# A change to a kernel

A Trainium2 kernel in Tile. Each change is traced through the code before it is run; then its result is given, and at the end why.

## The inputs

From the reference program:

~~~python
D_MODEL = 1024
BATCH = 1
SEQ = 2048
DEPTH = 1
HEAD_DIM = 128
DN_HEADS = D_MODEL // 256
DN_WIDTH = DN_HEADS * HEAD_DIM
CONV_WIDTH = 4
CHUNK = 64
SWA_GROUPS = ((128, 1), (512, 4), (2048, 16))
N_GROUPS = 3
SWA_HEADS = D_MODEL // 256
SWA_WIDTH = SWA_HEADS * HEAD_DIM
ROPE_DIM = HEAD_DIM // 4
ROPE_THETA = 500000.0
N_BRANCHES = 2
EPS = 1e-6
NEG_INF = -1e30
IN_SIZES = (3 * DN_WIDTH, DN_WIDTH, DN_HEADS, DN_HEADS,
            N_GROUPS * SWA_WIDTH, N_GROUPS * SWA_WIDTH, N_GROUPS * SWA_WIDTH, SWA_WIDTH,
            N_BRANCHES * D_MODEL)
IN_COLS = sum(IN_SIZES)
kernel_name = "hybrid_gated_deltanet_dilated_swa_block"
_drawn_inputs = setup_inputs
def setup_inputs(seed: int = 0) -> dict:
    key = jax.random.key(seed)
    ks = jax.random.split(key, 13)
    f32 = jnp.float32
    x = jax.random.normal(ks[0], (BATCH, SEQ, D_MODEL), f32)
    norm_w = 1.0 + 0.02 * jax.random.normal(ks[1], (DEPTH, D_MODEL), f32)
    w_in = jax.random.normal(ks[2], (DEPTH, D_MODEL, IN_COLS), f32) * D_MODEL ** -0.5
    conv_w = jax.random.normal(ks[3], (DEPTH, CONV_WIDTH, 1, 3 * DN_WIDTH), f32) * CONV_WIDTH ** -0.5
    dn_a_log = jnp.log(jax.random.uniform(ks[4], (DEPTH, DN_HEADS), f32, 1.0, 16.0))
    dn_dt_bias = 0.1 * jax.random.normal(ks[5], (DEPTH, DN_HEADS), f32)
    dn_norm_w = 1.0 + 0.02 * jax.random.normal(ks[6], (DEPTH, HEAD_DIM), f32)
    q_norm_w = 1.0 + 0.02 * jax.random.normal(ks[7], (DEPTH, N_GROUPS, HEAD_DIM), f32)
    k_norm_w = 1.0 + 0.02 * jax.random.normal(ks[8], (DEPTH, N_GROUPS, HEAD_DIM), f32)
    w_branch_dn = jax.random.normal(ks[9], (DEPTH, DN_WIDTH, D_MODEL), f32) * DN_WIDTH ** -0.5
    w_branch_swa = jax.random.normal(ks[10], (DEPTH, SWA_WIDTH, D_MODEL), f32) * SWA_WIDTH ** -0.5
    w_out = jax.random.normal(ks[11], (DEPTH, D_MODEL, D_MODEL), f32) * D_MODEL ** -0.5
    return {"x": x, "norm_w": norm_w, "w_in": w_in, "conv_w": conv_w, "dn_a_log": dn_a_log,
            "dn_dt_bias": dn_dt_bias, "dn_norm_w": dn_norm_w, "q_norm_w": q_norm_w, "k_norm_w": k_norm_w,
            "w_branch_dn": w_branch_dn, "w_branch_swa": w_branch_swa, "w_out": w_out}
def setup_inputs(seed=0):
    import zlib
    import numpy as np
    out = dict(_drawn_inputs(seed))
    spreads = {}
    factors = {'norm_w': 5.165,
     'dn_a_log': 3.44,
     'dn_dt_bias': 8.0,
     'dn_norm_w': 8.0,
     'q_norm_w': 8.0,
     'k_norm_w': 8.0}
    for name, (base, spread) in spreads.items():
        noise = np.random.default_rng([zlib.crc32(name.encode()), seed]).standard_normal(out[name].shape)
        drawn = base * np.exp(spread * noise) if base else spread * noise
        out[name] = __import__('jax').numpy.asarray(drawn.astype(out[name].dtype))
    for name, factor in factors.items():
        out[name] = (out[name] * factor).astype(out[name].dtype)
    return out
~~~

## The kernel

This version passes the check below. Parts that the changes do not touch are left out, as marked.

~~~python
import numpy as np
from contextlib import ExitStack
import concourse.bass as bass
from concourse import mybir
F32 = mybir.dt.float32
F32R = mybir.dt.float32r
AF = mybir.ActivationFunctionType
ALU = mybir.AluOpType
PSUM = bass.MemoryType.PSUM
P = 128
T = 2048
D = 1024
KT = D // P
NB = 4
H = 4
G = 3
EPS = 1e-6
NEG = -1e30
SCALE = P ** -0.5
RECW = 704
R_KD, R_KT, R_LO, R_AT, R_QT, R_VS = 0, 128, 256, 320, 448, 576
NIN = 9224
AB_UNIT = (0, 2)
C_DN = 0
C_DNZ = 1536
C_AB = 2048
C_SQ = 2056
C_SK = C_SQ + 1536
C_SV = C_SK + 1536
C_SZ = C_SV + 1536
C_GT = C_SZ + 512
def dr(ap, off, dims):
    return bass.AP(tensor=ap.tensor, offset=ap.offset + off, ap=[list(d) for d in dims])
class Net:
    def __init__(self, ctx, tc, ins, out):
        self.ctx, self.tc, self.nc = ctx, tc, tc.nc
        self.i, self.out = ins, out
    def scratch(self, name, shape):
        return self.tc.dram_tile(shape, F32, name=name)
    def setup(self):
        tc, nc, ctx, i = self.tc, self.nc, self.ctx, self.i
        self.cp = cp = ctx.enter_context(tc.tile_pool(name="const", bufs=1))
        hp = ctx.enter_context(tc.tile_pool(name="hp", bufs=1))
        self.rawp = ctx.enter_context(tc.tile_pool(name="rawp", bufs=3))
        self.ps = ctx.enter_context(tc.tile_pool(name="ps", bufs=2, space=PSUM))
        self.hh = hp.tile([P, NB, KT, 512], F32R, name="hh")
        self.hl = hp.tile([P, NB, KT, 512], F32R, name="hl")
        self.hhf = self.hh.bitcast(F32)
        self.ident = cp.tile([P, P], F32, name="ident")
        self.mhalf = cp.tile([P, 8], F32, name="mhalf")
        nc.vector.memset(self.mhalf, -0.5)
        self.ab = cp.tile([P, 8, 16], F32, name="ab")
# ... lines 53 to 55 left out
        self.gcscr = self.scratch("gcscr", [2 * H * T])
# ... lines 57 to 66 left out
    def split(self, raw, h, l, eng):
        self.nc.scalar.activation(h, raw, AF.Copy)
        eng.tensor_tensor(out=l, in0=raw, in1=h.bitcast(F32), op=ALU.subtract)
    def x_setup(self, xp):
        nc = self.nc
        self.xp = xp
        self.xt, self.xn = {}, {}
        self.x_load(0)
        self.nwb = xp.tile([P, D], F32, name="nwb", bufs=1)
        nc.sync.dma_start(self.nwb, dr(self.i["norm_w"], 0, [[0, P], [1, D]]))
        nc.sync.dma_start(self.ident, self.i["ident"])
        self.x_norm(0)
    def x_load(self, t):
        self.xt[t] = self.xp.tile([P, D], F32, name="xt", bufs=2)
        self.nc.sync.dma_start(self.xt[t], dr(self.i["x"], P * t * D, [[D, P], [1, D]]))
    def x_norm(self, t):
        nc = self.nc
        xt = self.xt.pop(t)
        st = self.xp.tile([P, 2], F32, name="xst", bufs=2)
        xn = self.xn[t] = self.xp.tile([P, D], F32, name="xn", bufs=2)
        nc.scalar.activation(xn, xt, AF.Square, accum_out=st[:, 0:1])
        nc.gpsimd.tensor_scalar(out=st[:, 0:1], in0=st[:, 0:1], scalar1=1.0 / D, scalar2=EPS,
                                op0=ALU.mult, op1=ALU.add)
        nc.gpsimd.tensor_tensor(out=st[:, 1:2], in0=st[:, 0:1], in1=self.mhalf[:, 0:1], op=ALU.pow)
        nc.vector.scalar_tensor_tensor(out=xn, in0=xt, scalar=st[:, 1:2], in1=self.nwb, op0=ALU.mult, op1=ALU.mult)
    def x_trans(self, t):
# ... lines 93 to 95 left out
        for half in range(2):
            pt = self.ps.tile([P, 512], F32, name="mm", bufs=3)
# ... lines 98 to 105 left out
    def swa_setup(self, sp):
        nc, i = self.nc, self.i
        self.sp = sp
        self.mask = sp.tile([P, 384], F32, name="mask", bufs=1)
        self.kq = sp.tile([P, 2, 3, P], F32R, name="kq", bufs=1)
        nc.vector.memset(self.kq[:, :, 0:2, :].bitcast(F32), 0.0)
        self.slot = 0
        self.rope = sp.tile([P, 16, 32], F32, name="rope", bufs=1)
        self.att = []
        self.att_next = 0
    def w384(self, wp, h, g, first=False):
        nc, i = self.nc, self.i
        if h == 0:
            self.wqk = self.sp.tile([P, 2, P], F32, name="wqk", bufs=1)
# ... lines 120 to 122 left out
        wh = wp[0].tile([P, KT, wp[1]], F32R, name="wh")
        wl = wp[0].tile([P, KT, wp[1]], F32R, name="wl")
        yield wh, wl, wqk
        if (h, g) == AB_UNIT:
            raw = self.rawp.tile([P, 4, P], F32, name="raw")[:, 0, 0:KT * 8].rearrange("p (k c) -> p k c", c=8)
            nc.sync.dma_start(raw, dr(i["w_in"], C_AB, [[NIN, P], [P * NIN, KT], [1, 8]]))
            self.split(raw, wh[:, :, 384:], wl[:, :, 384:], nc.gpsimd)
        for k in (0, 4):
            for j, c in enumerate((C_SQ, C_SK, C_SV)):
                raw = self.rawp.tile([P, 4, P], F32, name="raw")
# ... lines 133 to 137 left out
    def s_proj(self, s, ks):
        nc = self.nc
        if s["pr"] is None:
            s["pr"] = self.ps.tile([P, 512], F32, name="mm", bufs=3)
        pr, (wh, wl, _), t = s["pr"], s["w"], s["t"]
        cs = slice((t % 4) * P, (t % 4) * P + P)
        w = 392 if (s["h"], s["g"]) == AB_UNIT else 384
        for k in ks:
            a, b = self.hh[:, t // 4, k, cs], self.hl[:, t // 4, k, cs]
            nc.tensor.matmul(pr[:, :w], a, wh[:, k, :w], start=(k == 0), stop=False)
            nc.tensor.matmul(pr[:, :w], a, wl[:, k, :w], start=False, stop=False)
            nc.tensor.matmul(pr[:, :w], b, wh[:, k, :w], start=False, stop=(k == KT - 1))
    def s_norm(self, s):
        nc, sp, g, t = self.nc, self.sp, s["g"], s["t"]
        pr = s["pr"]
        st = sp.tile([P, 4], F32, name="st", bufs=2)
        if g:
            rec = sp.tile([P, 3, P], F32, name="rec", bufs=2)
            qk, v = rec[:, 0:2, :], rec[:, 2, :]
        else:
            qk = s["qk"] = sp.tile([P, 2, P], F32, name="qk", bufs=3)
            v = s["v"] = sp.tile([P, P], F32, name="v", bufs=6)
# ... lines 160 to 171 left out
        t1 = sp.tile([P, 2, 2, 16], F32, name="t1", bufs=1)
        t2 = sp.tile([P, 2, 2, 16], F32, name="t2", bufs=1)
# ... lines 174 to 183 left out
    def a_load(self, a):
        if a["g"]:
            g, u = a["g"], a["i"]
            off, st = (512 * (u % 4) + u // 4, 4) if g == 1 else (u, 16)
            src = self.rscr[a["h"]][g - 1]
            qk = a["qk"] = self.sp.tile([P, 2, P], F32, name="qk", bufs=3)
            v = a["v"] = self.sp.tile([P, P], F32, name="v", bufs=6)
            self.nc.sync.dma_start(qk.rearrange("p a c -> p (a c)"), dr(src, off * 384, [[st * 384, P], [1, 256]]))
            self.nc.sync.dma_start(v, dr(src, off * 384 + 256, [[st * 384, P], [1, P]]))
        else:
            a["qk"], a["v"] = a["s"]["qk"], a["s"]["v"]
    def a_trans(self, a):
        nc = self.nc
        pt = self.ps.tile([P, 512], F32, name="tp", bufs=2)
        for j in range(2):
            nc.tensor.transpose(pt[:, j * P:(j + 1) * P], a["qk"][:, 1 - j, :], self.ident)
        src = pt[:, :256].rearrange("p (a c) -> p a c", c=P)
        if a["g"] == 2:
            a["kqT"] = self.sp.tile([P, 2, P], F32, name="kqT", bufs=1)
# ... lines 203 to 207 left out
    def a_score(self, a):
        nc, sp, slot = self.nc, self.sp, a["slot"]
        lo, hi = a["span"] = (0, 256) if a["prev"] else (slot * P, slot * P + P)
        sc = self.ps.tile([P, 512], F32, name="sc", bufs=2)
# ... lines 212 to 218 left out
        ol = a["ol"] = sp.tile([P, 130], F32, name="ol", bufs=3)
# ... lines 220 to 223 left out
        p = a["p"] = sp.tile([P, 256], F32, name="p", bufs=2)
        nc.scalar.activation(p[:, lo:hi], sc[:, 256 + lo:256 + hi], AF.Exp, bias=ol[:, 128:129], scale=SCALE,
                             accum_out=ol[:, 129:130])
    def a_ptrans(self, a):
        nc, sp, (lo, hi) = self.nc, self.sp, a["span"]
        pt = self.ps.tile([P, 512], F32, name="tp", bufs=2)
        for c in range(lo, hi, P):
            nc.tensor.transpose(pt[:, c:c + P], a["p"][:, c:c + P], self.ident)
        pT = a["pT"] = sp.tile([P, 256], F32, name="pT", bufs=2)
        nc.scalar.activation(pT[:, lo:hi], pt[:, lo:hi], AF.Copy)
    def a_pv(self, a):
        nc, g, u, slot = self.nc, a["g"], a["i"], a["slot"]
        po = self.ps.tile([P, 512], F32, name="po", bufs=1)
        if a["prev"]:
            nc.tensor.matmul(po[:, :P], a["pT"][:, P - slot * P:256 - slot * P], a["prev"]["v"], start=True, stop=False)
        nc.tensor.matmul(po[:, :P], a["pT"][:, slot * P:slot * P + P], a["v"], start=not a["prev"], stop=True)
        ol = a["ol"]
        nc.vector.tensor_copy(ol[:, :P], po[:, :P])
        row = G * H * 130
        off, st = ((128 * u, 1), (512 * (u % 4) + u // 4, 4), (u, 16))[g]
        nc.sync.dma_start(dr(self.oscr, off * row + (g * H + a["h"]) * 130, [[st * row, P], [1, 130]]), ol)
    def att_add(self, s, step):
        g, h, t = s["g"], s["h"], s["t"]
        if g == 0:
            new = [(t, t > 0, step + 2)]
        elif t < 15:
            return
        else:
            new = [(u, g == 1 and u % 4 > 0, step + 3) for u in range(16)]
        for u, has, ready in new:
            at = max(ready, self.att[-1]["at"] + 1) if self.att else ready
            self.slot = 1 - self.slot
            self.att.append(dict(g=g, h=h, i=u, s=s, at=at, slot=self.slot, prev=self.att[-1] if has else None))
# ... lines 257 to 314 left out
    def att_drain(self):
        while self.att:
            self.att_slots(self.step, 0)
            self.att_slots(self.step, 1)
            self.att_slots(self.step, 2)
            self.step += 1
    def at(self, delay, fn):
        self.ev.append((self.tick + delay, len(self.ev), fn))
    def hook(self):
        self.tick += 1
        while True:
            due = sorted([e for e in self.ev if e[0] <= self.tick], key=lambda e: e[:2])
            if not due:
                return
            self.ev.remove(due[0])
            due[0][2]()
    def att_background(self):
        def go(which):
            if not self.att:
                return
            self.att_slots(self.step, which)
            if which == 2:
                self.step += 1
            self.at(1, lambda: go((which + 1) % 3))
        self.at(1, lambda: go(0))
    def w128(self, c):
        wh = self.wp.tile([P, KT, P], F32R, name="wh1", bufs=2)
        wl = self.wp.tile([P, KT, P], F32R, name="wl1", bufs=2)
        nc = self.nc
        for k in (0, 4):
            raw = self.rawp.tile([P, 4, P], F32, name="raw")
            nc.sync.dma_start(raw, dr(self.i["w_in"], k * P * NIN + c, [[NIN, P], [P * NIN, 4], [1, P]]))
            self.split(raw, wh[:, k:k + 4, :], wl[:, k:k + 4, :], nc.gpsimd)
        return wh, wl
    def cunits(self, units, pre, tail):
        nc = self.nc
        w = self.w128(units[0][0])
        for u, (c, fn) in enumerate(units):
            if u in pre:
                pre[u]()
            wh, wl = w
            for n in range(NB):
                if u + 1 == len(units) and n == 2:
                    tail()
                pr = self.ps.tile([P, 512], F32, name="mm", bufs=3)
                for k in range(KT):
                    a, b = self.hh[:, n, k, :], self.hl[:, n, k, :]
                    nc.tensor.matmul(pr, wh[:, k, :], a, start=(k == 0), stop=False)
                    nc.tensor.matmul(pr, wh[:, k, :], b, start=False, stop=False)
                    nc.tensor.matmul(pr, wl[:, k, :], a, start=False, stop=(k == KT - 1))
                    if k % 2:
                        self.hook()
                fn(n, pr)
                if n == 0 and u + 1 < len(units):
                    w = self.w128(units[u + 1][0])
    def flush(self):
        while self.ev:
            self.hook()
    def dn_setup(self, wp, sm, dp):
        nc, i = self.nc, self.i
        self.wp, self.dp = wp, dp
        self.cw = sm.tile([P, 12, 4], F32, name="cw", bufs=1)
        for j in range(4):
            nc.sync.dma_start(self.cw[:, :, j], dr(i["conv_w"], j * 1536, [[1, P], [P, 12]]))
        self.cmask = sm.tile([P, P], F32, name="cmask", bufs=1)
        nc.sync.dma_start(self.cmask, i["cmask"])
        col = lambda n: sm.tile([P, 64], F32, name=n, bufs=1)
        self.beta, self.ngc, self.nlc, self.egc, self.ek, self.eglb = (
            col(n) for n in ("beta", "ngc", "nlc", "egc", "ek", "eglb"))
        self.nbr, self.ksn, self.vss, self.cq = (col(n) for n in ("nbr", "ksn", "vss", "cq"))
    def ab_math(self):
        nc, i, dp = self.nc, self.i, self.dp
        with self.tc.tile_pool(name="abp", bufs=1) as ap:
            tt = lambda n, w=P: ap.tile([64, w], F32, name=n)
            B, A = tt("B"), tt("A")
            pt = self.ps.tile([P, 512], F32, name="tp", bufs=2)
# ... lines 391 to 397 left out
            V = nc.vector
# ... lines 399 to 402 left out
            nc.scalar.activation(u, y, AF.Abs)
            nc.scalar.activation(u, u, AF.Exp, scale=-1.0)
            V.tensor_scalar(out=s, in0=u, scalar1=2.0, scalar2=None, op0=ALU.add)
            V.reciprocal(s, s)
# ... lines 407 to 420 left out
            V.tensor_copy(s2[:, 1:], gc[:, :P - 1])
            V.tensor_tensor(out=u, in0=gc, in1=s2, op=ALU.subtract)
            V.tensor_tensor(out=e, in0=y, in1=u, op=ALU.subtract)
            V.tensor_tensor(out=u, in0=gc, in1=u, op=ALU.subtract)
            V.tensor_tensor(out=s2, in0=s2, in1=u, op=ALU.subtract)
            V.tensor_tensor(out=e, in0=e, in1=s2, op=ALU.add)
            V.tensor_tensor_scan(out=u, data0=q, data1=e, initial=0.0, op0=ALU.mult, op1=ALU.add)
            nc.sync.dma_start(dr(self.gcscr, 0, [[P, 64], [1, P]]), gc)
            nc.sync.dma_start(dr(self.gcscr, H * T, [[P, 64], [1, P]]), u)
            V.tensor_scalar(out=B, in0=B, scalar1=-80.0, scalar2=None, op0=ALU.max)
            nc.scalar.activation(B, B, AF.Exp, scale=-1.0)
            V.tensor_scalar(out=B, in0=B, scalar1=1.0, scalar2=None, op0=ALU.add)
            V.reciprocal(B, B)
# ... lines 434 to 436 left out
            V.tensor_tensor(out=e1, in0=gc, in1=u, op=ALU.add)
            nc.scalar.activation(e1, e1, AF.Exp)
            V.scalar_tensor_tensor(out=e2, in0=ng, scalar=gc[:, P - 1:P], in1=nl, op0=ALU.add, op1=ALU.add)
            nc.scalar.activation(e2, e2, AF.Exp, bias=u[:, P - 1:P])
            V.tensor_copy(e3, e1[:, 127:128].to_broadcast([64, P]))
            pt = self.ps.tile([P, 512], F32, name="tp", bufs=2)
            id64 = self.ident[:64, :64]
            for j, (src, dst) in enumerate(((B, self.beta), (ng, self.ngc), (e1, self.egc), (e2, self.ek), (nl, self.nlc))):
                nc.tensor.transpose(pt[:, j * 64:(j + 1) * 64], src, id64)
                V.tensor_copy(dst, pt[:, j * 64:(j + 1) * 64])
            nc.tensor.matmul(pt[:, 320:384], e3, id64, start=True, stop=True)
            V.tensor_copy(self.eglb, pt[:, 320:384])
    def conv(self, n, ct, pr, dst):
        nc, dp = self.nc, self.dp
        xr = dp.tile([P, 515], F32, name="xr", bufs=2)
        if n == 0:
            nc.gpsimd.memset(xr[:, 0:3], 0.0)
        else:
            nc.vector.tensor_copy(xr[:, 0:3], self.xr[:, 512:515])
        self.xr = xr
        nc.scalar.activation(xr[:, 3:515], pr, AF.Copy)
        acc = dp.tile([P, 512], F32, name="acc", bufs=2)
        w = self.cw[:, ct, :]
        nc.scalar.activation(acc, pr, AF.Identity, scale=w[:, 3:4])
        for j in (2, 1, 0):
            nc.vector.scalar_tensor_tensor(out=acc, in0=xr[:, j:j + 512], scalar=w[:, j:j + 1], in1=acc,
                                           op0=ALU.mult, op1=ALU.add)
        nc.scalar.activation(dst, acc, AF.Tanh, scale=0.5)
        nc.vector.scalar_tensor_tensor(out=dst, in0=dst, scalar=1.0, in1=acc, op0=ALU.add, op1=ALU.mult)
    def recput(self, n, h, col, width, src, parts=P):
        self.nc.sync.dma_start(dr(self.rec, n * 4 * P * H * RECW + h * RECW + col,
                                  [[H * RECW, parts], [P * H * RECW, 4], [1, width]]), src)
    def k_block(self, h, n, pr):
        nc, dp = self.nc, self.dp
        if n == 0:
            self.kT = dp.tile([P, T], F32, name="kT", bufs=1)
            self.E = dp.tile([P, 16, P], F32, name="E", bufs=1)
        kT, E = self.kT[:, n * 512:(n + 1) * 512], self.E
        self.conv(n, 4 + h, pr, kT)
        self.recput(n, h, R_KT, P, kT.rearrange("p (a c) -> p a c", c=P))
        gcb = dp.tile([P, 2, 4, P], F32, name="gcb", bufs=1)
        nc.sync.dma_start(gcb.rearrange("p a b c -> p a (b c)"),
                          dr(self.gcscr, h * T + n * 512, [[0, P], [H * T, 2], [1, 512]]))
        En = E[:, n * 4:n * 4 + 4, :]
        nc.vector.tensor_tensor(out=gcb[:, 1], in0=gcb[:, 1], in1=self.cmask.unsqueeze(1).to_broadcast([P, 4, P]),
                                op=ALU.add)
        for t in range(4):
            c = h * 16 + n * 4 + t
            nc.vector.scalar_tensor_tensor(out=gcb[:, 0, t], in0=gcb[:, 0, t], scalar=self.ngc[:, c:c + 1],
                                           in1=gcb[:, 1, t], op0=ALU.add, op1=ALU.add)
            nc.scalar.activation(En[:, t, :], gcb[:, 0, t], AF.Exp, bias=self.nlc[:, c:c + 1])
        ss = dp.tile([P, 12], F32, name="ss", bufs=2)
        kd = dp.tile([P, 4, P], F32, name="st4", bufs=2)
        def pe(t0):
            pt = self.ps.tile([P, 512], F32, name="tp", bufs=2)
            for t in (t0, t0 + 1):
                nc.tensor.transpose(pt[:, (t - t0) * P:(t - t0 + 1) * P], kT[:, t * P:(t + 1) * P], self.ident)
            for t in (t0, t0 + 1):
                c = h * 16 + n * 4 + t
                a = pt[:, (t - t0) * P:(t - t0 + 1) * P]
                nc.scalar.activation(kd[:, t, :], a, AF.Square, accum_out=ss[:, t:t + 1])
                nc.scalar.activation(kd[:, t, :], a, AF.Identity, scale=self.ek[:, c:c + 1])
            if t0 == 2:
                fin()
        def fin():
            cs = slice(h * 16 + n * 4, h * 16 + n * 4 + 4)
            self.recput(n, h, R_KD, P, kd)
            G = nc.gpsimd
            G.tensor_scalar(out=ss[:, 0:4], in0=ss[:, 0:4], scalar1=4 * EPS, scalar2=None, op0=ALU.add)
            G.tensor_tensor(out=ss[:, 4:8], in0=ss[:, 0:4], in1=self.mhalf[:, 0:4], op=ALU.pow)
            G.tensor_tensor(out=ss[:, 8:12], in0=ss[:, 4:8], in1=self.beta[:, cs], op=ALU.mult)
            G.tensor_scalar(out=self.vss[:, cs], in0=ss[:, 8:12], scalar1=0.5, scalar2=None, op0=ALU.mult)
            G.tensor_tensor(out=ss[:, 8:12], in0=ss[:, 8:12], in1=ss[:, 4:8], op=ALU.mult)
            G.tensor_scalar(out=self.nbr[:, cs], in0=ss[:, 8:12], scalar1=-1.0, scalar2=None, op0=ALU.mult)
            G.tensor_tensor(out=self.ksn[:, cs], in0=self.nbr[:, cs], in1=self.egc[:, cs], op=ALU.mult)
        self.at(8, lambda: pe(0))
        self.at(9, lambda: pe(2))
    def q_block(self, h, n, pr):
        nc, dp = self.nc, self.dp
        qT = dp.tile([P, 512], F32, name="qT", bufs=2)
        self.conv(n, h, pr, qT)
        self.recput(n, h, R_QT, P, qT.rearrange("p (a c) -> p a c", c=P))
        kT, E = self.kT, self.E
        ss = dp.tile([P, 12], F32, name="ss", bufs=2)
        sq = dp.tile([P, P], F32, name="sq", bufs=1)
        kqh = dp.tile([P, 4, 2, P], F32R, name="kqh", bufs=1)
        kql = dp.tile([P, 4, 2, P], F32R, name="kql", bufs=1)
        la = dp.tile([P, 4, 2, P], F32, name="la", bufs=1)
        kv, qv = (a.rearrange("p (a c) -> p a c", c=P) for a in (kT[:, n * 512:(n + 1) * 512], qT))
        nc.scalar.activation(kqh[:, :, 0, :], kv, AF.Copy)
        nc.gpsimd.tensor_tensor(out=kql[:, :, 0, :], in0=kv, in1=kqh[:, :, 0, :].bitcast(F32), op=ALU.subtract)
        nc.scalar.activation(kqh[:, :, 1, :], qv, AF.Copy)
        nc.vector.tensor_tensor(out=kql[:, :, 1, :], in0=qv, in1=kqh[:, :, 1, :].bitcast(F32), op=ALU.subtract)
        def pe(t0):
            pt = self.ps.tile([P, 512], F32, name="tp", bufs=2)
            pk = self.ps.tile([P, 512], F32, name="sc", bufs=2)
            for t in (t0, t0 + 1):
                b = pk[:, (t - t0) * 256:(t - t0) * 256 + 256]
                rh, rl = (a[:, t].rearrange("p a c -> p (a c)") for a in (kqh, kql))
                nc.tensor.transpose(pt[:, (t - t0) * P:(t - t0 + 1) * P], qT[:, t * P:(t + 1) * P], self.ident)
                nc.tensor.matmul(b, kqh[:, t, 0, :], rh, start=True, stop=False)
                nc.tensor.matmul(b, kqh[:, t, 0, :], rl, start=False, stop=False)
                nc.tensor.matmul(b, kql[:, t, 0, :], rh, start=False, stop=True)
            for t in (t0, t0 + 1):
                nc.scalar.activation(sq, pt[:, (t - t0) * P:(t - t0 + 1) * P], AF.Square, accum_out=ss[:, t:t + 1])
            nc.vector.tensor_tensor(out=la[:, t0:t0 + 2], in0=pk.rearrange("p (a b c) -> p a b c", b=2, c=P),
                                    in1=E[:, n * 4 + t0:n * 4 + t0 + 2, :].unsqueeze(2).to_broadcast([P, 2, 2, P]),
                                    op=ALU.mult)
            if t0 == 2:
                cs = slice(h * 16 + n * 4, h * 16 + n * 4 + 4)
                lt = la[:, :, 0, :]
                self.recput(n, h, R_AT, P, la[:, :, 1, :])
                self.recput(n, h, R_LO, 64, lt[0:64, :, 64:128], 64)
                for s in (0, 1):
                    nc.sync.dma_start(dr(self.lscr, ((h * 16 + n * 4) * 2 + s) * 4096, [[64, 64], [8192, 4], [1, 64]]),
                                      lt[s * 64:(s + 1) * 64, :, s * 64:(s + 1) * 64])
                G = nc.gpsimd
                G.tensor_scalar(out=ss[:, 0:4], in0=ss[:, 0:4], scalar1=4 * EPS, scalar2=None, op0=ALU.add)
                G.tensor_tensor(out=ss[:, 4:8], in0=ss[:, 0:4], in1=self.mhalf[:, 0:4], op=ALU.pow)
                G.tensor_scalar(out=self.cq[:, cs], in0=ss[:, 4:8], scalar1=SCALE, scalar2=None, op0=ALU.mult)
        self.at(8, lambda: pe(0))
        self.at(9, lambda: pe(2))
    def v_block(self, h, n, pr):
        nc, dp = self.nc, self.dp
        vT = dp.tile([P, 512], F32, name="qT", bufs=2)
        self.conv(n, 8 + h, pr, vT)
        vs = dp.tile([P, 4, P], F32, name="st4", bufs=2)
        def pe():
            pt = self.ps.tile([P, 512], F32, name="tp", bufs=2)
            for t in range(4):
                nc.tensor.transpose(pt[:, t * P:(t + 1) * P], vT[:, t * P:(t + 1) * P], self.ident)
            for t in range(4):
                c = h * 16 + n * 4 + t
                nc.scalar.activation(vs[:, t, :], pt[:, t * P:(t + 1) * P], AF.Identity, scale=self.vss[:, c:c + 1])
            self.recput(n, h, R_VS, P, vs)
        self.at(8, pe)
    def nb_out(self):
        nc = self.nc
        pt = self.ps.tile([P, 512], F32, name="tp", bufs=2)
        nc.tensor.transpose(pt[:64, :P], self.nbr, self.ident)
        t = self.dp.tile([64, P], F32, name="nbt", bufs=1)
        nc.vector.tensor_copy(t, pt[:64, :P])
        nc.sync.dma_start(dr(self.nbscr, 0, [[P, 64], [1, P]]), t)
    def inverse(self, ip, done):
        nc = self.nc
        M = ip.tile([P, 64, 64], F32, name="M", bufs=1)
        Z = ip.tile([P, 4096], F32, name="Z", bufs=1)
        nb = ip.tile([P, 64], F32, name="nb", bufs=1)
        nc.sync.dma_start(nb, dr(self.nbscr, 0, [[64, P], [1, 64]]))
        nc.sync.dma_start(Z, dr(self.lscr, 0, [[4096, P], [1, 4096]]))
        V = nc.vector
        V.tensor_tensor(out=M, in0=Z.rearrange("p (j i) -> p i j", i=64), in1=nb.unsqueeze(2).to_broadcast([P, 64, 64]),
                        op=ALU.mult)
        V.memset(M[:, 0, :], 0.0)
        V.memset(M[:, 0, 0:1], 1.0)
        def row(i):
            if i == 64:
                nc.sync.dma_start(dr(self.vscr, 0, [[4096, P], [1, 4096]]), M.rearrange("p c i -> p (c i)"))
                zt = Z.rearrange("p (i c) -> p i c", c=64)
                nc.scalar.activation(zt[:, 0:32, :], M.rearrange("p c i -> p i c")[:, 0:32, :], AF.Copy)
                V.tensor_copy(zt[:, 32:64, :], M.rearrange("p c i -> p i c")[:, 32:64, :])
                nc.sync.dma_start(dr(self.tscr, 0, [[4096, P], [1, 4096]]), Z)
                done()
                return
            pr = Z[:, :i * i].rearrange("p (c j) -> p c j", j=i)
            V.tensor_tensor(out=pr, in0=M[:, 0:i, 0:i], in1=M[:, i, 0:i].unsqueeze(1).to_broadcast([P, i, i]), op=ALU.mult)
            V.memset(M[:, i, :], 0.0)
            V.memset(M[:, i, i:i + 1], 1.0)
            V.tensor_reduce(out=M[:, 0:i, i:i + 1], in_=pr, axis=mybir.AxisListType.X, op=ALU.add)
            self.at(max(1, round((2 * i * i / 960.0 + 0.5) / 1.3)), lambda: row(i + 1))
        self.at(1, lambda: row(1))
    def scan(self, qp, done):
        nc = self.nc
        S = [qp.tile([P, P], F32, name=f"S{h}", bufs=1) for h in range(H)]
        for h in range(H):
            nc.gpsimd.memset(S[h], 0.0)
        vb = [qp.tile([P, H, P], F32, name=f"vb{j}", bufs=1) for j in range(2)]
        lo = [qp.tile([64, H, 64], F32, name=f"lo{j}", bufs=1) for j in range(2)]
        for j in range(2):
            nc.gpsimd.memset(vb[j], 0.0)
        t1 = [qp.tile([64, H, 64], F32, name=f"t1{j}", bufs=1) for j in range(2)]
        rec = {}
        def load(t):
            rec[t] = r = qp.tile([P, H, RECW], F32, name="rec", bufs=2)
            src = lambda col, w: dr(self.rec, t * P * H * RECW + col, [[H * RECW, P], [RECW, H], [1, w]])
            nc.sync.dma_start(r[:, :, 0:256], src(0, 256))
            nc.sync.dma_start(r[:, :, R_AT:RECW], src(R_AT, RECW - R_AT))
            nc.sync.dma_start(lo[t % 2],
                              dr(self.rec, t * P * H * RECW + R_LO, [[H * RECW, 64], [RECW, H], [1, 64]]))
            nc.sync.dma_start(t1[t % 2], dr(self.tscr, t * 2 * 4096, [[64, 64], [32 * 4096, H], [1, 64]]))
            for s in (0, 1):
                nc.sync.dma_start(vb[t % 2][s * 64:(s + 1) * 64, :, s * 64:(s + 1) * 64],
                                  dr(self.vscr, (t * 2 + s) * 4096, [[64, 64], [32 * 4096, H], [1, 64]]))
        def prep(t, half):
# ... lines 631 to 633 left out
            if half == 0:
                pz = self.ps.tile([P, 512], F32, name="sc", bufs=2)
                for h in range(H):
                    nc.tensor.matmul(pz[64:P, h * 64:h * 64 + 64], l[0:64, h, :], t1[t % 2][:, h, :], start=True, stop=True)
                z = self.zs = qp.tile([P, H, 64], F32, name="zs", bufs=1)
# ... lines 639 to 641 left out
            else:
                pz = self.ps.tile([P, 512], F32, name="sc", bufs=2)
# ... lines 644 to 647 left out
        def stage(t, g, st, x):
# ... lines 649 to 652 left out
            if st == 0:
                p1 = self.ps.tile([P, 512], F32, name="sc", bufs=2)
                qs = x["qs"] = qp.tile([P, 256], F32, name="qs", bufs=2)
                rr = x["r"] = qp.tile([P, 256], F32, name="rr", bufs=2)
# ... lines 657 to 665 left out
            elif st == 1:
                p2 = x["p2"] = self.ps.tile([P, 512], F32, name="tp", bufs=2)
                for j, h in enumerate(hs):
                    nc.tensor.matmul(p2[:, sl(j)], vb[t % 2][:, h, :], x["r"][:, sl(j)], start=True, stop=True)
                vn = x["vn"] = qp.tile([P, 256], F32, name="vn", bufs=2)
                nc.scalar.activation(vn, p2[:, :256], AF.Copy)
            elif st == 2:
                p4 = self.ps.tile([P, 512], F32, name="po", bufs=1)
# ... lines 674 to 683 left out
                os = qp.tile([P, 256], F32, name="os", bufs=2)
                ss = qp.tile([P, 8], F32, name="oss", bufs=2)
                for j, h in enumerate(hs):
                    nc.scalar.activation(os[:, sl(j)], o[:, sl(j)], AF.Square, accum_out=ss[:, j:j + 1])
                G = nc.gpsimd
# ... lines 689 to 718 left out
    def z_block(self, i, n, pr):
        nc = self.nc
        t = self.gp.tile([P, 512], F32, name="gt", bufs=2)
        nc.scalar.activation(t, pr, AF.Tanh, scale=0.5)
        nc.vector.scalar_tensor_tensor(out=t, in0=t, scalar=1.0, in1=pr, op0=ALU.add, op1=ALU.mult)
        nc.sync.dma_start(dr(self.zscr, i * P * T + n * 512, [[T, P], [1, 512]]), t)
    def g_block(self, i, n, pr):
        nc = self.nc
        t = self.gp.tile([P, 512], F32, name="gt", bufs=2)
        nc.scalar.activation(t, pr, AF.Tanh, scale=0.5)
        nc.sync.dma_start(dr(self.gscr, i * P * T + n * 512, [[T, P], [1, 512]]), t)
    def fin_setup(self, fp):
        nc, i = self.nc, self.i
        self.fp = fp
        self.dnw = fp.tile([P, 1], F32, name="dnw", bufs=1)
        nc.sync.dma_start(self.dnw, dr(i["dn_norm_w"], 0, [[1, P], [1, 1]]))
        nc.vector.tensor_scalar(out=self.dnw, in0=self.dnw, scalar1=0.5, scalar2=None, op0=ALU.mult)
        half = lambda a, j: a[:, 2 * j:2 * j + 2].rearrange("p n k c -> p (n k c)").rearrange("p (k c) -> p k c", c=D)
        self.wbh, self.wbl = half(self.hh, 0), half(self.hl, 0)
        self.woh, self.wol = half(self.hh, 1), half(self.hl, 1)
    def w_fin(self, which, k0, m):
        nc, i = self.nc, self.i
        raw = self.fp.tile([P, 4, P], F32, name="raw2", bufs=3) if k0 else self.rawp.tile([P, 4, P], F32, name="raw")
        src = (i["w_branch_dn"] if k0 == 0 else i["w_branch_swa"]) if which == 0 else i["w_out"]
        off = 0 if which == 0 else k0 * P * D
        nc.sync.dma_start(raw, dr(src, off + m * P, [[D, P], [P * D, 4], [1, P]]))
        h, l = ((self.wbh, self.wbl), (self.woh, self.wol))[which]
        hv, lv = h[:, k0:k0 + 4, m * P:(m + 1) * P], l[:, k0:k0 + 4, m * P:(m + 1) * P]
        nc.scalar.activation(hv, raw, AF.Copy)
        eng = nc.gpsimd if (k0 and m % 2) else nc.vector
        eng.tensor_tensor(out=lv, in0=raw, in1=hv.bitcast(F32), op=ALU.subtract)
    def combine(self, t):
        nc, fp, V = self.nc, self.fp, self.nc.vector
        oc = fp.tile([P, G, H, 130], F32, name="oc", bufs=1)
        nc.sync.dma_start(oc.rearrange("p g h c -> p (g h c)"), dr(self.oscr, t * P * G * H * 130, [[G * H * 130, P], [1, G * H * 130]]))
        sm = fp.tile([P, 4, 12], F32, name="cs", bufs=1)
# ... lines 755 to 764 left out
        o = fp.tile([P, H, P], F32, name="osw", bufs=2)
# ... lines 766 to 771 left out
    def o_load(self, t, x):
        nc, fp = self.nc, self.fp
        od = fp.tile([P, H, P], F32, name="od", bufs=2)
        nc.sync.dma_start(od.rearrange("p h c -> p (h c)"), dr(self.odn, t * P * 512, [[512, P], [1, 512]]))
        x[t] = (od, self.combine(t))
    def o_prep(self, t, b, x, oh, ol):
        nc, fp = self.nc, self.fp
        z = fp.tile([P, H, P], F32, name="z", bufs=2)
        nc.sync.dma_start(z, dr(self.zscr, b * 4 * P * T + t * P, [[T, P], [P * T, 4], [1, P]]))
        pt = self.ps.tile([P, 512], F32, name="tp", bufs=2)
        for h in range(H):
            nc.tensor.transpose(pt[:, h * P:(h + 1) * P], x[t][b][:, h, :], self.ident)
        nc.vector.scalar_tensor_tensor(out=z, in0=pt.rearrange("p (h c) -> p h c", c=P),
                                       scalar=(0.5 if b else self.dnw), in1=z, op0=ALU.mult, op1=ALU.mult)
        hv, lv = oh[:, b * 4:b * 4 + 4, (t % 2) * P:(t % 2) * P + P], ol[:, b * 4:b * 4 + 4, (t % 2) * P:(t % 2) * P + P]
        nc.scalar.activation(hv, z, AF.Copy)
        nc.gpsimd.tensor_tensor(out=lv, in0=z, in1=hv.bitcast(F32), op=ALU.subtract)
    def fin_y(self, nb, m, oh, ol, mh, ml):
        nc, fp = self.nc, self.fp
        gt = fp.tile([P, 2, 256], F32, name="gt4", bufs=3)
        nc.sync.dma_start(gt, dr(self.gscr, m * P * T + nb * 256, [[T, P], [8 * P * T, 2], [1, 256]]))
        pr = self.ps.tile([P, 512], F32, name="mm", bufs=3)
# ... lines 794 to 806 left out
    def fin_out(self, t, half, mh, ml):
        nc, lp = self.nc, self.lp
        xt = lp.tile([P, 512], F32, name="xo", bufs=2)
        nc.sync.dma_start(xt, dr(self.i["x"], t * P * D + half * 512, [[D, P], [1, 512]]))
        pr = self.ps.tile([P, 512], F32, name="mm", bufs=3)
# ... lines 812 to 818 left out
        ot = lp.tile([P, 512], F32, name="ot", bufs=2)
        nc.vector.scalar_tensor_tensor(out=ot, in0=pr, scalar=0.5, in1=xt, op0=ALU.mult, op1=ALU.add)
        nc.sync.dma_start(dr(self.out, t * P * D + half * 512, [[D, P], [1, 512]]), ot)
    def o_start(self, nb, x, d=0):
        oh = self.fp.tile([P, KT, 256], F32R, name="oh", bufs=1)
        ol = self.fp.tile([P, KT, 256], F32R, name="ol2", bufs=1)
        for j, (t, b) in enumerate(((2 * nb, 0), (2 * nb, 1), (2 * nb + 1, 0), (2 * nb + 1, 1))):
            self.at(d + 2 * j, lambda t=t, b=b: self.o_prep(t, b, x, oh, ol))
        if d == 0:
            self.hook()
        return oh, ol
    def run(self):
        from functools import partial
        tc = self.tc
        tile_ = dict(reuse_waits="tile")
        pool = lambda st, name, side="left": st.enter_context(tc.tile_pool(name=name, bufs=1, side=side, **tile_))
# ... lines 835 to 841 left out
        def get_b():
            if not wpb:
                wpb.append(pool(wst, "wpb"))
            return wpb[0]
        self.swa([(h, g) for g in range(G) for h in range(H)], [lambda: (wpa, 392), lambda: (get_b(), 384)], xst)
        wst.close()
        cst, smst, dst, ist, qst, fst = (ExitStack() for _ in range(6))
        sm = pool(cst, "sm")
        wp = pool(cst, "w1")
        self.gp = pool(cst, "gp")
        self.dn_setup(wp, sm, self.gp)
        self.att_background()
        self.at(2, self.ab_math)
        xo = {}
        def open_dn():
            while self.att:
                self.hook()
            sws.close()
            self.dp = pool(dst, "dp", "right")
        def start_inverse():
            self.nb_out()
            dst.close()
            self.inverse(pool(ist, "ip", "right"), start_scan)
        def start_scan():
            ist.close()
            self.scan(pool(qst, "qp", "right"), start_fin)
        def start_fin():
            qst.close()
            self.fin_setup(pool(fst, "fp", "right"))
            self.o_load(0, xo)
            self.at(8, lambda: self.o_load(1, xo))
            self.at(12, lambda: xo.update(o0=self.o_start(0, xo)))
        pieces = [(0, k0, m) for m in range(8) for k0 in (0, 4)] + [(1, k0, m) for m in range(8) for k0 in (0, 4)]
        pieces.reverse()
        def take(n):
            for _ in range(n):
                if pieces:
                    self.w_fin(*pieces.pop())
        def tail():
            for j in range(8):
                self.at(j + 1, lambda: take(2))
        zu = [(C_DNZ + j * P, partial(self.z_block, j)) for j in range(4)]
        zu += [(C_SZ + j * P, partial(self.z_block, 4 + j)) for j in range(4)]
        gu = [(C_GT + j * P, partial(self.g_block, j)) for j in range(16)]
        du = []
        for h in range(H):
            for j, f in ((1, self.k_block), (0, self.q_block), (2, self.v_block)):
                du.append((C_DN + j * 512 + h * P, partial(f, h)))
        first, rest = zu[:3], zu[3:] + gu
        self.cunits(first + du + rest, {3: open_dn, 15: lambda: self.at(9, start_inverse)}, tail)
        self.flush()
# ... lines 893 to 896 left out
        for nb in range(nbk):
            mh = self.lp.tile([P, KT, 256], F32R, name="mh", bufs=1)
            ml = self.lp.tile([P, KT, 256], F32R, name="ml", bufs=1)
            if nb + 1 < nbk:
                d = 0 if nb else 8
                self.at(4 + d, lambda: self.o_load(2 * nb + 2, xo))
                self.at(10 + d, lambda: self.o_load(2 * nb + 3, xo))
            for m in range(8):
                self.fin_y(nb, m, oh, ol, mh, ml)
# ... lines 906 to 914 left out
def consts():
    ident = np.eye(P, dtype=np.float32)
    o = np.arange(P)
    cur = np.where(o[None, :] <= o[:, None], 0.0, NEG)
    mask = np.concatenate([cur, np.where(o[None, :] >= o[:, None], 0.0, NEG), cur], axis=1).astype(np.float32)
    inv = np.float32(500000.0) ** (-np.arange(0, 32, 2, dtype=np.float32) / np.float32(32))
    pos = np.arange(T, dtype=np.float32).reshape(16, P).T
    ang = (pos[:, :, None] * inv.astype(np.float32)).astype(np.float64)
    c, s = np.cos(ang), np.sin(ang)
    rope = np.concatenate([c, s], axis=2).astype(np.float32)
    cmask = np.where(o[None, :] >= o[:, None], 0.0, NEG).astype(np.float32)
    return {"cmask": cmask, "ident": ident, "mask": mask, "rope": rope}
_INS = ["x", "norm_w", "w_in", "conv_w", "dn_a_log", "dn_dt_bias", "dn_norm_w", "q_norm_w", "k_norm_w",
        "w_branch_dn", "w_branch_swa", "w_out"]
def kernel(**inputs):
# ... lines 930 to 936 left out
    for name, a in data.items():
        arrays[f"in_{name}_dram"] = a
        ins[name] = nc.dram_tensor(f"in_{name}_dram", a.shape, mybir.dt.from_np(a.dtype), kind="ExternalInput").ap()
    out = nc.dram_tensor("out_0_dram", (1, T, D), F32, kind="ExternalOutput").ap()
# ... lines 941 to 946 left out
~~~

## The check

Each version is built for the chip and then run in the instruction-level simulator with its race detector on. The run must end, and the outputs must be finite and agree with the reference within bounds. A version can fail by a data race, a semaphore race, a deadlock, NaN or inf, wrong values, a read of memory that it has not written, or a refusal by the build. The simulator fills memory that was never written with NaN and refuses most reads of bytes that still belong to an earlier tile. Tile gives a tile its slot at its first write; tiles of one tag take their slots in the order in which the code first writes them, while other ready work may be reordered; a deadlock over slots is found when the kernel is built. The race detector takes semaphore waits and drains, with what follows from them, as order. Queue order serves between TensorE's matmuls and transposes, except in the row-tile case below; on another engine it does not order a compute instruction's write after an earlier compute instruction's read, whatever the distance. It also counts as data races, when nothing orders them, two engines on one PSUM bank and 32-partition quadrant, reads included; two matmuls from different row tiles of one tiling mode into one bank and quadrant; and two Pool instructions in which different Q7 cores both read or both write the same 16 partitions, the cores being counted from each operand's start partition. A wait on an engine's compute instruction covers its earlier compute instructions. Most reads of SBUF or PSUM bytes last written under another tensor's name are refused, padding included.

## Change 1, to the kernel above

~~~diff
--- before.py
+++ after.py
@@ -446,7 +446,7 @@
                 V.tensor_copy(dst, pt[:, j * 64:(j + 1) * 64])
             nc.tensor.matmul(pt[:, 320:384], e3, id64, start=True, stop=True)
             V.tensor_copy(self.eglb, pt[:, 320:384])
-    def conv(self, n, ct, pr, dst):
+    def conv(self, n, ct, pr, dst, then):
         nc, dp = self.nc, self.dp
         xr = dp.tile([P, 515], F32, name="xr", bufs=2)
         if n == 0:
@@ -461,32 +461,51 @@
         for j in (2, 1, 0):
             nc.vector.scalar_tensor_tensor(out=acc, in0=xr[:, j:j + 512], scalar=w[:, j:j + 1], in1=acc,
                                            op0=ALU.mult, op1=ALU.add)
-        nc.scalar.activation(dst, acc, AF.Tanh, scale=0.5)
-        nc.vector.scalar_tensor_tensor(out=dst, in0=dst, scalar=1.0, in1=acc, op0=ALU.add, op1=ALU.mult)
+        def gate():
+            nc.scalar.activation(dst, acc, AF.Tanh, scale=0.5)
+            nc.vector.scalar_tensor_tensor(out=dst, in0=dst, scalar=1.0, in1=acc, op0=ALU.add, op1=ALU.mult)
+            then()
+        self.at(3, gate)
     def recput(self, n, h, col, width, src, parts=P):
         self.nc.sync.dma_start(dr(self.rec, n * 4 * P * H * RECW + h * RECW + col,
                                   [[H * RECW, parts], [P * H * RECW, 4], [1, width]]), src)
-    def k_block(self, h, n, pr):
-        nc, dp = self.nc, self.dp
+    def e_load(self):
+        if self.e_next < H * NB:
+            h, n = divmod(self.e_next, NB)
+            self.e_next += 1
+            gcb = self.dp.tile([P, 2, 4, P], F32, name="gcb", bufs=2)
+            self.nc.sync.dma_start(gcb.rearrange("p a b c -> p a (b c)"),
+                                   dr(self.gcscr, h * T + n * 512, [[0, P], [H * T, 2], [1, 512]]))
+            self.e_in.append((h, n, gcb))
+    def e_step(self):
+        if not self.e_in:
+            return
+        nc = self.nc
+        h, n, gcb = self.e_in.pop(0)
         if n == 0:
-            self.kT = dp.tile([P, T], F32, name="kT", bufs=1)
-            self.E = dp.tile([P, 16, P], F32, name="E", bufs=1)
-        kT, E = self.kT[:, n * 512:(n + 1) * 512], self.E
-        self.conv(n, 4 + h, pr, kT)
-        self.recput(n, h, R_KT, P, kT.rearrange("p (a c) -> p a c", c=P))
-        gcb = dp.tile([P, 2, 4, P], F32, name="gcb", bufs=1)
-        nc.sync.dma_start(gcb.rearrange("p a b c -> p a (b c)"),
-                          dr(self.gcscr, h * T + n * 512, [[0, P], [H * T, 2], [1, 512]]))
-        En = E[:, n * 4:n * 4 + 4, :]
-        nc.vector.tensor_tensor(out=gcb[:, 1], in0=gcb[:, 1], in1=self.cmask.unsqueeze(1).to_broadcast([P, 4, P]),
+            self.E[h] = self.dp.tile([P, 16, P], F32, name="E", bufs=2)
+        En = self.E[h][:, n * 4:n * 4 + 4, :]
+        nc.gpsimd.tensor_tensor(out=gcb[:, 1], in0=gcb[:, 1], in1=self.cmask.unsqueeze(1).to_broadcast([P, 4, P]),
                                 op=ALU.add)
         for t in range(4):
             c = h * 16 + n * 4 + t
             nc.vector.scalar_tensor_tensor(out=gcb[:, 0, t], in0=gcb[:, 0, t], scalar=self.ngc[:, c:c + 1],
                                            in1=gcb[:, 1, t], op0=ALU.add, op1=ALU.add)
+        for t in range(4):
+            c = h * 16 + n * 4 + t
             nc.scalar.activation(En[:, t, :], gcb[:, 0, t], AF.Exp, bias=self.nlc[:, c:c + 1])
+        self.at(4, self.e_load)
+    def k_block(self, h, n, pr):
+        nc, dp = self.nc, self.dp
+        if n == 0:
+            self.kT = dp.tile([P, T], F32, name="kT", bufs=1)
+        kT = self.kT[:, n * 512:(n + 1) * 512]
         ss = dp.tile([P, 12], F32, name="ss", bufs=2)
         kd = dp.tile([P, 4, P], F32, name="st4", bufs=2)
+        def then():
+            self.recput(n, h, R_KT, P, kT.rearrange("p (a c) -> p a c", c=P))
+            self.at(6, lambda: pe(0))
+            self.at(7, lambda: pe(2))
         def pe(t0):
             pt = self.ps.tile([P, 512], F32, name="tp", bufs=2)
             for t in (t0, t0 + 1):
@@ -509,31 +528,35 @@
             G.tensor_tensor(out=ss[:, 8:12], in0=ss[:, 8:12], in1=ss[:, 4:8], op=ALU.mult)
             G.tensor_scalar(out=self.nbr[:, cs], in0=ss[:, 8:12], scalar1=-1.0, scalar2=None, op0=ALU.mult)
             G.tensor_tensor(out=self.ksn[:, cs], in0=self.nbr[:, cs], in1=self.egc[:, cs], op=ALU.mult)
-        self.at(8, lambda: pe(0))
-        self.at(9, lambda: pe(2))
+        self.conv(n, 4 + h, pr, kT, then)
+        if h == 0:
+            self.at(4, self.e_step)
     def q_block(self, h, n, pr):
         nc, dp = self.nc, self.dp
         qT = dp.tile([P, 512], F32, name="qT", bufs=2)
-        self.conv(n, h, pr, qT)
-        self.recput(n, h, R_QT, P, qT.rearrange("p (a c) -> p a c", c=P))
-        kT, E = self.kT, self.E
+        kT, E = self.kT, self.E[h]
         ss = dp.tile([P, 12], F32, name="ss", bufs=2)
         sq = dp.tile([P, P], F32, name="sq", bufs=1)
         kqh = dp.tile([P, 4, 2, P], F32R, name="kqh", bufs=1)
         kql = dp.tile([P, 4, 2, P], F32R, name="kql", bufs=1)
         la = dp.tile([P, 4, 2, P], F32, name="la", bufs=1)
         kv, qv = (a.rearrange("p (a c) -> p a c", c=P) for a in (kT[:, n * 512:(n + 1) * 512], qT))
-        nc.scalar.activation(kqh[:, :, 0, :], kv, AF.Copy)
-        nc.gpsimd.tensor_tensor(out=kql[:, :, 0, :], in0=kv, in1=kqh[:, :, 0, :].bitcast(F32), op=ALU.subtract)
-        nc.scalar.activation(kqh[:, :, 1, :], qv, AF.Copy)
-        nc.vector.tensor_tensor(out=kql[:, :, 1, :], in0=qv, in1=kqh[:, :, 1, :].bitcast(F32), op=ALU.subtract)
+        def then():
+            self.recput(n, h, R_QT, P, qT.rearrange("p (a c) -> p a c", c=P))
+            for j, src in enumerate((kv, qv)):
+                nc.scalar.activation(kqh[:, :, j, :], src, AF.Copy)
+                nc.gpsimd.tensor_tensor(out=kql[:, :, j, :], in0=src, in1=kqh[:, :, j, :].bitcast(F32),
+                                        op=ALU.subtract)
+            self.at(6, lambda: pe(0))
+            self.at(7, lambda: pe(2))
         def pe(t0):
             pt = self.ps.tile([P, 512], F32, name="tp", bufs=2)
             pk = self.ps.tile([P, 512], F32, name="sc", bufs=2)
             for t in (t0, t0 + 1):
+                nc.tensor.transpose(pt[:, (t - t0) * P:(t - t0 + 1) * P], qT[:, t * P:(t + 1) * P], self.ident)
+            for t in (t0, t0 + 1):
                 b = pk[:, (t - t0) * 256:(t - t0) * 256 + 256]
                 rh, rl = (a[:, t].rearrange("p a c -> p (a c)") for a in (kqh, kql))
-                nc.tensor.transpose(pt[:, (t - t0) * P:(t - t0 + 1) * P], qT[:, t * P:(t + 1) * P], self.ident)
                 nc.tensor.matmul(b, kqh[:, t, 0, :], rh, start=True, stop=False)
                 nc.tensor.matmul(b, kqh[:, t, 0, :], rl, start=False, stop=False)
                 nc.tensor.matmul(b, kql[:, t, 0, :], rh, start=False, stop=True)
@@ -554,12 +577,10 @@
                 G.tensor_scalar(out=ss[:, 0:4], in0=ss[:, 0:4], scalar1=4 * EPS, scalar2=None, op0=ALU.add)
                 G.tensor_tensor(out=ss[:, 4:8], in0=ss[:, 0:4], in1=self.mhalf[:, 0:4], op=ALU.pow)
                 G.tensor_scalar(out=self.cq[:, cs], in0=ss[:, 4:8], scalar1=SCALE, scalar2=None, op0=ALU.mult)
-        self.at(8, lambda: pe(0))
-        self.at(9, lambda: pe(2))
+        self.conv(n, h, pr, qT, then)
     def v_block(self, h, n, pr):
         nc, dp = self.nc, self.dp
         vT = dp.tile([P, 512], F32, name="qT", bufs=2)
-        self.conv(n, 8 + h, pr, vT)
         vs = dp.tile([P, 4, P], F32, name="st4", bufs=2)
         def pe():
             pt = self.ps.tile([P, 512], F32, name="tp", bufs=2)
@@ -569,7 +590,9 @@
                 c = h * 16 + n * 4 + t
                 nc.scalar.activation(vs[:, t, :], pt[:, t * P:(t + 1) * P], AF.Identity, scale=self.vss[:, c:c + 1])
             self.recput(n, h, R_VS, P, vs)
-        self.at(8, pe)
+        self.conv(n, 8 + h, pr, vT, lambda: self.at(5, pe))
+        if h + 1 < H:
+            self.at(4, self.e_step)
     def nb_out(self):
         nc = self.nc
         pt = self.ps.tile([P, 512], F32, name="tp", bufs=2)
@@ -858,6 +881,9 @@
                 self.hook()
             sws.close()
             self.dp = pool(dst, "dp", "right")
+            self.E, self.e_in, self.e_next = {}, [], 0
+            self.e_load()
+            self.e_load()
         def start_inverse():
             self.nb_out()
             dst.close()
@@ -888,7 +914,7 @@
             for j, f in ((1, self.k_block), (0, self.q_block), (2, self.v_block)):
                 du.append((C_DN + j * 512 + h * P, partial(f, h)))
         first, rest = zu[:3], zu[3:] + gu
-        self.cunits(first + du + rest, {3: open_dn, 15: lambda: self.at(9, start_inverse)}, tail)
+        self.cunits(first + du + rest, {3: open_dn, 15: lambda: self.at(12, start_inverse)}, tail)
         self.flush()
         cst.close()
         self.lp = pool(fst, "lp")
~~~

### Trace

1. Hunks in order.
- `conv` gains `then`; the Tanh and the multiply move into `gate`, queued by `self.at(3, gate)`. Tags `acc` and the `dst` tiles are touched.
- `e_load` and `e_step` are new. Tag `gcb` goes from `bufs=1` to `bufs=2`, tag `E` from `bufs=1` to `bufs=2`; the mask add moves to `nc.gpsimd`.
- `k_block` loses the E work; `pe` is queued from `then` at 6 and 7.
- `q_block` reads `self.E[h]`; both `kql` subtractions run on Pool; the transposes into `tp` precede the matmuls into `sc`.
- `v_block` queues `pe` at 5 after the gate and, for h below 3, an `e_step`.
- `open_dn` sets `E`, `e_in`, `e_next` and calls `e_load` twice. `start_inverse` moves from 9 to 12.

2. Ticks of the gate. `cunits` calls `hook` at k = 1, 3, 5, 7, so a block is 4 ticks. A block called at tick T has its gate at T+3; k and q have `pe` at T+9 and T+10, v at T+8. The next block is called at T+4. `acc` of block n is read at T+3 and its slot is next wanted by block n+2 at T+8, so that tag is in order.

3. Is `qT` reused too soon? The first write is at T+3, the last PE read at T+10. Block n+2 first writes at T+11. From q n=3 to v: v n=0 writes at T+7, v n=1 at T+11, after q's T+10. v n=0 is read at T+12, and v n=2 writes at T+15. No conflict.

4. Does `kqh` with `bufs=1` deadlock? Block n+1 writes it at T+7, before block n's matmuls at T+9 and T+10 in code order. Those matmuls need only block n's operands and a `tp` and an `sc` slot, whose earlier tiles belong to work that is ready. None needs block n+1's `kqh`. Ready work can be placed first, so no cycle is formed. `la` is written at T+9 and T+10 and by the next block at T+13.

5. Does `e_step` ever find its list empty? Loads 0 and 1 come in `open_dn`. With the first k block at T0, steps run at T0+4, +8, +12, +16, and loads of items 2 to 5 at T0+8, +12, +16, +20. Item 2 is loaded at +8 and used at +12; item 3 at +12 and used at +16. Then v of heads 0, 1 and 2 take items 4 to 7, 8 to 11, 12 to 15. `divmod(15, 4)` is (3, 3), the last; the next `e_load` fails `self.e_next < H * NB`. The count is 16 and the list never runs dry.

6. Is `self.E[h]` present for q? `E[0]` is created at T0+4 and q n=0 of head 0 is called at T0+16. `E[1]` is filled during v of head 0 and the first 4 ticks of k of head 1, before its q. `E[2]` takes the slot of `E[0]` during v of head 1, long after q of head 0. All four sixteenths groups are written before `pe` reads them.

7. Operands. `gcb` and `cmask` are SBUF, so Pool is legal, and both start at partition 0. In `sc`, each column half still runs its three matmuls in sequence, and the second half's `start=True` comes after the first is complete; its clearing of bits leaves data alone. The transposes target another bank.

8. End of `dp`. The last v block is at T, with `pe` at T+8; `start_inverse` is at T+12. No later event uses `dp`. The inverse starts 3 ticks later; whether the scan still ends before `tail` depends on left-out lines of `scan`.

9. Space. `E` grows by 16*128*4 = 8192 bytes per partition, `gcb` by 2*4*128*4 = 4096, together 12288. Is there room while `dp` is open? First the pools open beside it:
- `hp`: `hh` and `hl`, 4*8*512*4 = 65536 each, 131072.
- `rawp`: 3*2048 = 6144.
- `const`: `ident` 512, `mhalf` 32, `ab` 512, 1056, left-out tiles aside.
- `w1`: `wh1` and `wl1`, 2*4096 each, 16384.
- `sm`: `cw` 192, `cmask` 512, ten columns of 256, 3264.
- `gp`: `gt` 2*2048 = 4096.
The sum is 162016.

10. `dp` after the change: `kT` 8192, `E` 16384, `gcb` 8192, `xr` 2*2080 = 4160 (2060 padded to 32), `acc` 4096, `qT` 4096, `ss` 2*64 = 128, `sq` 512, `kqh` 4096, `kql` 4096, `la` 4096, `st4` 4096, `nbt` 512. The sum is 62656. With the others it is 224672 bytes. Before the change `dp` was 50368 and the total 212384.

11. Which limit applies? The Trainium skill (SBUF) gives 224 KiB active on trn2 less a 16 KiB scratch for DMA descriptors, about 208 KiB or 212992 bytes. The old total fits with 608 bytes to spare; the new one exceeds it by 11680. Could a smaller scratch be set in the left-out part of `kernel`? The 224672 would fit in 229376 only then, so this cannot be excluded from the printed lines.

12. Other phases test that reading. `swa` with both weight pools: `wpa` 2*12544 = 25088, `wpb` 24576, printed `sp` tiles about 24224, with 138272 of `hp`, `rawp` and `const`: 212160. The final phase with `lp`: 138272 + 47424 + 24576 = 210272. All stop just short of 212992 and none uses the next 16 KiB, which agrees with the 208 KiB limit.

13. Can anything be freed? `open_dn` closes `sws` before opening `dp`, so `sp` is already out of the sum. `hh` and `hl` are still read by every later unit, `wp`, `sm` and `gp` stay in `cst` until after `flush`, and `rawp` feeds `w128`. All of `dp`'s tags belong to one pool, so `E` and `gcb` do not share space with other tags.

14. Weighing. The ticks, slots and operands of the new schedule close. The doubled `E` and `gcb` put the `dp` phase 11680 bytes above the usable partition, on every schedule and before any simulation. The forecast is that the build refuses for lack of SBUF space; the remaining doubt is an unseen smaller scratch.

Verdict before the run: the build refuses it (chance of passing: 14 in 100).

### Result

The version was refused by the build.

~~~text
ValueError: Not enough space for pool "dp" with 61.1875 kb per partition, max_allocated=0 in MemoryType.SB. There was 49.625 kb per partition left
  Pool allocated at kernel.py:857
  line 968, in kernel: with ExitStack() as ctx:
~~~

## Trying a fix

Step 10 found this fault: its 62656 bytes are the 61.1875 kb wanted by pool "dp". The 49.625 kb left are 50816 bytes, so 11840 must go. Doubling both `E` and `gcb` added 12288; both counts must return to one, with loads and steps timed for single slots.

~~~diff
--- before.py
+++ after.py
@@ -474,5 +474,5 @@
             h, n = divmod(self.e_next, NB)
             self.e_next += 1
-            gcb = self.dp.tile([P, 2, 4, P], F32, name="gcb", bufs=2)
+            gcb = self.dp.tile([P, 2, 4, P], F32, name="gcb", bufs=1)
             self.nc.sync.dma_start(gcb.rearrange("p a b c -> p a (b c)"),
                                    dr(self.gcscr, h * T + n * 512, [[0, P], [H * T, 2], [1, 512]]))
@@ -484,5 +484,5 @@
         h, n, gcb = self.e_in.pop(0)
         if n == 0:
-            self.E[h] = self.dp.tile([P, 16, P], F32, name="E", bufs=2)
+            self.E[h] = self.dp.tile([P, 16, P], F32, name="E", bufs=1)
         En = self.E[h][:, n * 4:n * 4 + 4, :]
         nc.gpsimd.tensor_tensor(out=gcb[:, 1], in0=gcb[:, 1], in1=self.cmask.unsqueeze(1).to_broadcast([P, 4, P]),
@@ -495,5 +495,5 @@
             c = h * 16 + n * 4 + t
             nc.scalar.activation(En[:, t, :], gcb[:, 0, t], AF.Exp, bias=self.nlc[:, c:c + 1])
-        self.at(4, self.e_load)
+        self.at(1, self.e_load)
     def k_block(self, h, n, pr):
         nc, dp = self.nc, self.dp
@@ -593,5 +593,5 @@
         self.conv(n, 8 + h, pr, vT, lambda: self.at(5, pe))
         if h + 1 < H:
-            self.at(4, self.e_step)
+            self.at(7, self.e_step)
     def nb_out(self):
         nc = self.nc
@@ -884,5 +884,4 @@
             self.E, self.e_in, self.e_next = {}, [], 0
             self.e_load()
-            self.e_load()
         def start_inverse():
             self.nb_out()
~~~

`dp` falls to 50368 bytes, 448 below what is left. Each load now follows the previous `e_step` by one tick and precedes the next by three. The first step in `v_block` comes at q's T+11, after the last `E` read at T+10, so the single slot is free in code order. The risks are the later `start_inverse` against `tail`, which rests on left-out lines of `scan`, and faults of the deferred gate that the refusal hid. Passing is likely. Chance of passing: 83 in 100.

The patched version passed the check.

The run confirms that the version builds and passes with the smaller `dp`; the patched version was not run on a chip. It cures the fault, giving up the two-deep load and three ticks of the steps' lead in `v_block`. No run tested the timing hunks alone. "both counts must return to one" is too strong: 11840 bytes could come from other `dp` tags. "Each load" is false: the first follows no step, and items 4, 8 and 12 are loaded over three ticks early.

## Why change 1 failed

The deciding rule, that a pool must fit what the pools open beside it leave in the partition, comes from the message. The usable 208 KiB on the Trainium skill's SBUF page agrees with it. Before the change single buffers protected these lines: one `gcb` and one `E` let `dp` fit beside `hh` and `hl`, which stay in use after `sws` is closed.

On a chip. The build refuses this version, so no program exists and nothing reaches a chip.

The trace in hindsight. Steps 9 to 11 decided it, and the `dp` sum in step 10 is exact. Step 11 took 212992 bytes as the exact limit, which makes its margins and step 14's slightly false. Step 11, "608 bytes to spare", should be 448 by the message, and "exceeds it by 11680", repeated in step 14, should be 11840. Step 10's 224672 and old total of 212384 stand, and so do step 9's 162016 and the 138272 on which step 12's 212160 and 210272 rest: 162016 and the 50816 bytes left make 212832, so it is the 212992 that was 160 too high. The doubt about a smaller scratch is settled: the space did not suffice. Step 4's answer on `kqh` holds: the patched version keeps those lines and built without a deadlock. Step 8 left `scan` open; with `start_inverse` still at 12 the patched version passed.

To carry over. When a change raises `bufs` or doubles a tile in a pool, add up in bytes that pool and every pool open beside it, and compare with the usable space per partition, about 208 KiB. Treat left-out tiles as making the room smaller still.
